# A change to a kernel

A Trainium2 kernel in Tile. Each change is traced through the code before it is run; then its result is given, and at the end why.

## The inputs

From the reference program:

~~~python
D_MODEL = 1024
BATCH = 1
SEQ = 1024
DEPTH = 1
CTX_LEN = 256
GRID_W = 64
CHUNK = 2 * GRID_W
ROWS_PER_CHUNK = CHUNK // GRID_W
D_SSM = D_MODEL // 2
SSM_GROUP = 16
N_SSM_GROUPS = D_SSM // SSM_GROUP
SSM_STATE = 64
D_SGU = D_MODEL // 2
N_SGU_GROUPS = 8
SGU_GROUP = D_SGU // N_SGU_GROUPS
D_IN = 2 * D_SSM + 3 * D_SGU + 2 * D_MODEL
DEEPNORM_ALPHA = (2.0 * DEPTH) ** 0.25
DEEPNORM_BETA = (8.0 * DEPTH) ** -0.25
LN_EPS = 1e-6
DT_MIN = 1e-3
DT_MAX = 1e-1
kernel_name = 'hybrid_s5_sgu_parallel_gated_prefix_dit'
~~~

## The kernel

This version passes the check below. Parts that the changes do not touch are left out, as marked.

~~~python
from contextlib import ExitStack
import concourse.bass as bass
import concourse.tile as tile
from concourse import mybir
from concourse._compat import with_exitstack
from concourse.masks import make_identity
F32 = mybir.dt.float32
F32R = mybir.dt.float32r
I32 = mybir.dt.int32
AF = mybir.ActivationFunctionType
OP = mybir.AluOpType
AX = mybir.AxisListType
D = 1024
# ... lines 14 to 19 stand in the diff
UB, ZB, ZA, GA, GB = 0, 4, 8, 12, 20
C_MOD, C_BLK, C_GLU, C_D, C_UA = 0, 16, 44, 48, 52
R_VB, R_LG, R_GATE, R_BO, R_OG, R_OB = 0, 512, 1536, 2560, 3584, 4608
@with_exitstack
def mixer_kernel(ctx: ExitStack, tc: tile.TileContext, a, out):
    nc = tc.nc
    V, S, Pl, PE = nc.vector, nc.scalar, nc.gpsimd, nc.tensor
# ... lines 27 to 111 stand in the diff
        S.activation(dh, src, AF.Identity, bias=mods[:, k, 0, n:n + 1], scale=mods[:, k, 1, n:n + 1])
        w = src.shape[-1]
        f = TMP("hf")
        V.tensor_scalar(f[:, :w], src, mods[:, k, 1, n:n + 1], mods[:, k, 0, n:n + 1], op0=OP.mult, op1=OP.add)
        Pl.tensor_tensor(dl, f[:, :w], dh.bitcast(F32), op=OP.subtract)
# ... lines 117 to 126 stand in the diff
        if hth[k] is None:
            hth[k] = G(f"hh{k}", dt=F32R)
            htl[k] = G(f"hl{k}", dt=F32R)
        p = BANK(f"pt{k}{hf}")
        for i in range(4):
# ... lines 132 to 180 stand in the diff
    cth = [G(f"ch{i}", (128, 4, 256), F32R) for i in range(2)]
    ctl = [G(f"cl{i}", (128, 4, 256), F32R) for i in range(2)]
    for k in range(8):
        p = BANK(f"pc{k}")
        for j in range(2):
            PE.transpose(p[:, j * 128:(j + 1) * 128], xc[j][:, k * 128:(k + 1) * 128], ident)
        modulate(cth[k // 4][:, k % 4, :], ctl[k // 4][:, k % 4, :], p[:, :256], k, 1)
# ... lines 188 to 228 stand in the diff
            ts(t2, t2, cst, None, OP.add, None)
        tt(o, t0, t0, OP.mult)
        tt(t2, t2, o, OP.mult)
        tt(t2, t2, t0, OP.add)
        ts(t2, t2, 1.0, None, OP.add, None)
        ts(t0, t1, 0.5, MAGIC, OP.mult, OP.add)
        ts(t0, t0, MAGIC, None, OP.subtract, None)
        tt(t1, t1, t0, OP.subtract)
        ts(i0, t0, 127.0, 8388608.0, OP.add, OP.mult)
        ts(i1, t1, 127.0, 8388608.0, OP.add, OP.mult)
        tt(t2, t2, i0.bitcast(F32), OP.mult)
        tt(o, t2, i1.bitcast(F32), OP.mult)
    dtt, mag, ang = r_[0], r_[1], r_[2]
    exp_(dtt, ldt, r_[3], r_[4], r_[5], dti[:, 0, :], dti[:, 1, :])
    tt(r_[6], lr, dtt, OP.mult)
    exp_(mag, r_[6], r_[3], r_[4], r_[5], dti[:, 2, :], dti[:, 3, :])
    tt(ang, li, dtt, OP.mult)
# ... lines 246 to 254 stand in the diff
    ts(sn, sn, -1.6666654611e-1, None, OP.add, None)
    tt(sn, sn, z, OP.mult)
    tt(sn, sn, w, OP.mult)
    tt(sn, sn, w, OP.add)
    ts(cs, z, 2.443315711809948e-5, -1.388731625493765e-3, OP.mult, OP.add)
    tt(cs, cs, z, OP.mult)
# ... lines 261 to 274 stand in the diff
    pw = G("pw", (128, 8, 2, 64))
    ar, ai = pw[:, 0, 0, :], pw[:, 0, 1, :]
    t0, t1 = r_[11], r_[12]
    tt(t0, cs, eve, OP.mult)
    tt(t1, sn, odd, OP.mult)
    tt(t0, t0, t1, OP.subtract)
    tt(ar, mag, t0, OP.mult)
    tt(t0, sn, eve, OP.mult)
    tt(t1, cs, odd, OP.mult)
    tt(t0, t0, t1, OP.add)
    tt(ai, mag, t0, OP.mult)
    den, nr, fr, fi = r_[0], r_[3], r_[13], r_[14]
    tt(t0, lr, lr, OP.mult)
    tt(t1, li, li, OP.mult)
    tt(den, t0, t1, OP.add)
    V.reciprocal(den, den)
    ts(nr, ar, 1.0, None, OP.subtract, None)
    tt(t0, nr, lr, OP.mult)
    tt(t1, ai, li, OP.mult)
    tt(t0, t0, t1, OP.add)
    tt(fr, t0, den, OP.mult)
    tt(t0, ai, lr, OP.mult)
# ... lines 297 to 364 stand in the diff
                p = BANK(f"pA{b}{d}{h}", (128, 4, 128))
# ... lines 366 to 432 stand in the diff
                for h in range(2):
# ... lines 434 to 515 stand in the diff
            for i in range(4):
                g = 4 * h + i
                PE.matmul(p[:, i, :], um[:, g, :], mt[:, g, :], start=True, stop=False)
                for d in range(2):
                    PE.matmul(p[:, i, :], zs[d][:, g, :], cas[d][:, g].rearrange("p i h -> p (i h)"),
                              start=False, stop=d == 1)
            S.activation(gtk[:, :, 64 * h:64 * h + 64].rearrange("p t (g h) -> p g t h", h=16),
                         p.rearrange("p g (t h) -> p g t h", h=16), AF.Gelu_apprx_tanh)
        g_ = G(f"gT{b}")
        for h in range(2):
            p = BANK(f"pg{b}{h}")
            for i in range(4):
                PE.transpose(p[:, 128 * i:128 * i + 128], gtk[:, 4 * h + i, :], ident)
# ... lines 529 to 632 stand in the diff
        V.scalar_tensor_tensor(xr, xr, ALPHA, gbo, op0=OP.mult, op1=OP.add)
        r = G(f"r{t}")
# ... lines 635 to 650 stand in the diff
        p = [BANK(f"po{t}{h}") for h in range(2)]
        for h in range(2):
            for k in range(8):
                out_mm(t, h, k, p[h])
        out_tile(t, p)
def _layout(i):
    import numpy as np
    f = {k: np.asarray(v) for k, v in i.items()}
    o = {}
    o["x"] = f["x"][0]
    o["cc"] = np.stack([f["c"][0], f["c_ctx"]], -1).reshape(8, 128, 2).transpose(1, 0, 2)
    o["ctx"] = f["ctx"][0]
    wm = f["w_mod"][0]
    o["wm"] = wm[:, :2048].reshape(8, 128, 2, 8, 128).transpose(3, 2, 1, 0, 4)
    o["w_gate"] = wm[:, 2048:].reshape(8, 128, 1024)
# ... lines 666 to 672 stand in the diff
    def colunits(w):
        return w.reshape(4, 128, -1, 256).transpose(2, 1, 0, 3)
    o["w_glu"] = colunits(f["glu_w"][0])
    o["w_a"] = colunits(f["w_branch_a"][0])
    o["w_b"] = colunits(f["w_branch_b"][0])
    o["w_out"] = f["w_out"][0].reshape(8, 128, 1024)
# ... lines 679 to 685 stand in the diff
    o["log_dt"] = f["ssm_log_dt"][0].reshape(64)
    for n in ("b_re", "b_im"):
        o[n] = f["ssm_" + n][0].reshape(64, 64, 16).transpose(1, 0, 2)
    for n in ("c_re", "c_im"):
        o[n] = f["ssm_" + n][0].reshape(64, 16, 64).transpose(2, 0, 1)
    o["wst"] = f["sgu_w"][0].transpose(2, 0, 1)
    o["sgu_b"] = f["sgu_b"][0].reshape(4, 2, 128).transpose(1, 0, 2).reshape(2, 512)
    return {k: np.ascontiguousarray(v) for k, v in o.items()}
def kernel(**inputs):
    import concourse.bacc as _bacc
    from concourse.bass_utils import run_bass_kernel_spmd as _run
    nc = _bacc.Bacc("TRN2", target_bir_lowering=False, num_devices=1)
    arrays = {"in_" + k: v for k, v in _layout(inputs).items()}
    args = {k[3:]: nc.dram_tensor(k, v.shape, F32, kind="ExternalInput").ap() for k, v in arrays.items()}
# ... lines 700 to 703 left out
    return r.results[0]["out_0"].reshape(1, 1024, 1024)
~~~

## The check

Each version is built for the chip and then run in the instruction-level simulator with its race detector on. The run must end, and the outputs must be finite and agree with the reference within bounds. A version can fail by a data race, a semaphore race, a deadlock, NaN or inf, wrong values, a read of memory that it has not written, or a refusal by the build. The simulator fills memory that was never written with NaN and refuses most reads of bytes that still belong to an earlier tile. Tile gives a tile its slot at its first write; tiles of one tag take their slots in the order in which the code first writes them, while other ready work may be reordered; a deadlock over slots is found when the kernel is built.

## Change 1, to the kernel above

~~~diff
--- before.py
+++ after.py
@@ -14,6 +14,7 @@
 T = 8
 NC_ = 128
 NX = 32
+NSLOT = 161
 ALPHA = 2.0 ** 0.25
 EPS = 1e-6
 MAGIC = 12582912.0
@@ -27,85 +28,105 @@
     sb = ctx.enter_context(tc.tile_pool(name="sb", bufs=1))
     psum = ctx.enter_context(tc.tile_pool(name="psum", bufs=8, space=bass.MemoryType.PSUM))
     dram = ctx.enter_context(tc.tile_pool(name="dram", bufs=1, space=bass.MemoryType.DRAM))
-    NG = 31
-    def G(name, shape=(128, 1024), dt=F32):
-        return sb.tile(list(shape), dt, name=name, tag="g", bufs=NG)
-    def BIG(name, shape, dt=F32):
-        return sb.tile(list(shape), dt, name=name, tag="v20", bufs=2)
-    def RAW(name, shape=(128, 1024)):
-        return sb.tile(list(shape), F32, name=name, tag="raw", bufs=2)
-    def W4(name, shape, dt=F32R):
-        return sb.tile(list(shape), dt, name=name, tag="wsp", bufs=4)
-    def TMP(name, shape=(128, 512), dt=F32):
-        return sb.tile(list(shape), dt, name=name, tag="tmp", bufs=5)
-    def ST(name, shape):
-        return sb.tile(list(shape), F32, name=name, tag="st", bufs=8)
+    def pool_of(tag, bufs, dshape, ddt=F32):
+        def make(name, shape=dshape, dt=ddt):
+            return sb.tile(list(shape), dt, name=name, tag=tag, bufs=bufs)
+        return make
+    G = pool_of("g", 27, (128, 1024))
+    BIG = pool_of("big", 1, (128, 2 * NSLOT * 32))
+    RAW = pool_of("raw", 3, (128, 1024))
+    WSP = pool_of("wsp", 6, (128, 1024), F32R)
+    TMP = pool_of("tmp", 4, (128, 512))
+    ROW = pool_of("row", 2, (128, 1280))
+    ST = pool_of("st", 12, (128, 12))
     def C(name, shape, dt=F32):
         return sb.tile(list(shape), dt, name=name)
     def BANK(name, shape=(128, 512)):
         return psum.tile(list(shape), F32, name=name, tag="b", bufs=8)
     def dma(o, i):
         nc.sync.dma_start(o, i)
-    def row_bcast(off, n, nparts=128):
-        r = a["rows"]
+    def row_bcast(name, off, n, nparts=128):
+        r = a[name]
         return bass.AP(tensor=r.tensor, offset=r.offset + off, ap=[[0, nparts], [1, n]])
-    nsplit = [0]
-    def split(hi, lo, src):
+    def split(hi, lo, src, eng=None):
         S.activation(hi, src, AF.Copy)
-        nsplit[0] += 1
-        V.tensor_tensor(lo, src, hi.bitcast(F32), op=OP.subtract)
-    def wload(name, ap, shape, scale=None):
-        raw = RAW(name + "r", shape)
-        dma(raw, ap)
-        if scale is not None:
-            V.tensor_tensor(raw, raw, scale, op=OP.mult)
-        hi = W4(name + "h", shape)
-        lo = W4(name + "l", shape)
-        split(hi, lo, raw)
-        return hi, lo
+        (eng or Pl).tensor_tensor(lo, src, hi.bitcast(F32), op=OP.subtract)
     def mm3(o, wh, wl, rh, rl, first, last):
         PE.matmul(o, wh, rh, start=first, stop=False)
-        PE.matmul(o, wh, rl, start=False, stop=False)
-        PE.matmul(o, wl, rh, start=False, stop=last)
+        PE.matmul(o, wl, rh, start=False, stop=False)
+        PE.matmul(o, wh, rl, start=False, stop=last)
+    jobs, loaded, emitted = [], {}, [0]
+    def job(key, ap, shape, eng=None):
+        jobs.append((key, ap, shape, eng))
+    def emit_load():
+        key, ap, shape, eng = jobs[emitted[0]]
+        emitted[0] += 1
+        raw = RAW("r_" + key, shape)
+        dma(raw, ap)
+        hi, lo = WSP("h_" + key, shape), WSP("l_" + key, shape)
+        split(hi, lo, raw, eng)
+        loaded[key] = (hi, lo)
+    def weights(key, ahead=2):
+        i = [j[0] for j in jobs].index(key)
+        while emitted[0] < min(i + 1 + ahead, len(jobs)):
+            emit_load()
+        return loaded[key]
+    for q in range(4):
+        job(f"vb{q}", a["w_vb"][q], (128, 2, 512))
+    for i in range(8):
+        job(f"blk{i}", a["w_blk"][i], (128, 8, 128))
+    for i in range(ZA, ZA + 4):
+        job(f"blk{i}", a["w_blk"][i], (128, 8, 128))
+    for j in range(2):
+        job(f"glu{j}", a["w_glu"][j], (128, 4, 256))
+    for g0, w in ((GA, "w_a"), (GB, "w_b")):
+        for i in range(8):
+            job(f"blk{g0 + i}", a["w_blk"][g0 + i], (128, 8, 128))
+            if i % 2 == 0:
+                job(f"{w}{i // 2}", a[w][i // 2], (128, 4, 256))
     cc = C("cc", [128, 8, 2])
     dma(cc, a["cc"])
+    wmt = {}
+    def load_wm(k):
+        for s in range(2):
+            w = WSP(f"wm{k}{s}", (128, 8, 128), F32)
+            dma(w, a["wm"][k, s])
+            wmt[k, s] = w
+    xv = a["x"].rearrange("(t p) d -> t p d", p=128)
+    xn = {}
+    def load_x(t):
+        xn[t] = G(f"x{t}")
+        dma(xn[t], xv[t])
+    load_wm(0)
     cols = C("cols", [128, 56])
     dma(cols, a["cols"])
+    for t in range(4):
+        load_x(t)
+    load_wm(1)
     ident = C("ident", [128, 128])
     make_identity(nc, ident)
-    sgn = C("sgn", [128, 1])
-    Pl.memset(sgn[0:64], 1.0)
-    Pl.memset(sgn[64:128], -1.0)
     half = C("half", [128, 1])
     Pl.memset(half, -0.5)
+    ones = C("ones", [128, 128])
+    Pl.memset(ones, 1.0)
     sc = C("sc", [128, 8, 2])
     S.activation(sc, cc, AF.Silu)
     V.tensor_scalar(cols[:, 8:16], cols[:, 8:16], 1.0, None, op0=OP.add)
     mods = C("mods", [128, 8, 2, 2])
     def moments(src, name):
-        w = src.shape[-1]
-        n = w // 512
-        st = ST(name + "s", [128, n, 6])
+        n = src.shape[-1] // 512
+        st = ST(name + "s")[:, :6 * n].rearrange("p (n s) -> p n s", n=n)
         for i in range(n):
             V.bn_stats(st[:, i, :], src[:, i * 512:(i + 1) * 512])
-        mv = ST(name + "m", [128, 2])
-        V.bn_aggr(mv, st)
-        rs = ST(name + "r", [128, 1])
-        V.tensor_scalar(rs, mv[:, 1:2], EPS, None, op0=OP.add)
-        Pl.tensor_tensor(rs, rs, half, op=OP.pow)
-        return mv, rs
+        mv = ST(name + "m")
+        V.bn_aggr(mv[:, 0:2], st)
+        V.tensor_scalar(mv[:, 2:3], mv[:, 1:2], EPS, None, op0=OP.add)
+        Pl.tensor_tensor(mv[:, 3:4], mv[:, 2:3], half, op=OP.pow)
+        return mv, mv[:, 0:1], mv[:, 3:4]
     def norm_rows(x, name):
-        mv, rs = moments(x, name)
-        nm = ST(name + "n", [128, 1])
-        V.scalar_tensor_tensor(nm, mv[:, 0:1], -1.0, rs, op0=OP.mult, op1=OP.mult)
-        S.activation(x, x, AF.Identity, bias=nm, scale=rs)
-    xv = a["x"].rearrange("(t p) d -> t p d", p=128)
-    xn = []
-    def load_x(t):
-        x = G(f"x{t}")
-        dma(x, xv[t])
-        norm_rows(x, f"lx{t}")
-        xn.append(x)
+        mv, mu, rs = moments(x, name)
+        V.scalar_tensor_tensor(mv[:, 4:5], mu, -1.0, rs, op0=OP.mult, op1=OP.mult)
+        S.activation(x, x, AF.Identity, bias=mv[:, 4:5], scale=rs)
     hth = [None] * 8
     htl = [None] * 8
     def modulate(dh, dl, src, k, n):
@@ -117,10 +138,8 @@
     def mod(k):
         pm = BANK(f"pm{k}")
         for s in range(2):
-            w = RAW(f"wm{k}{s}", (128, 8, 128))
-            dma(w, a["wm"][k, s])
             for q in range(8):
-                PE.matmul(pm[:, 2 * s:2 * s + 2], w[:, q, :], sc[:, q, :], start=q == 0, stop=q == 7)
+                PE.matmul(pm[:, 2 * s:2 * s + 2], wmt[k, s][:, q, :], sc[:, q, :], start=q == 0, stop=q == 7)
         V.tensor_tensor(mods[:, k], pm[:, 0:4].rearrange("p (s n) -> p s n", s=2),
                         cols[:, k:k + 9:8].unsqueeze(2).to_broadcast([128, 2, 2]), op=OP.add)
     def trans_h(k, hf):
@@ -132,49 +151,70 @@
             PE.transpose(p[:, i * 128:(i + 1) * 128], xn[4 * hf + i][:, k * 128:(k + 1) * 128], ident)
         sl = slice(hf * 512, hf * 512 + 512)
         modulate(hth[k][:, sl], htl[k][:, sl], p, k, 0)
-    uwh = BIG("uwh", [128, 4, 2, 512], F32R)
-    uwl = BIG("uwl", [128, 4, 2, 512], F32R)
+    uw = BIG("uw", (128, 2, 4, 2, 512), F32R)
     def load_uw(q):
         raw = RAW(f"uw{q}", (128, 2, 512))
         dma(raw, a["w_ua"][q])
-        split(uwh[:, q], uwl[:, q], raw)
+        split(uw[:, 0, q], uw[:, 1, q], raw)
+    def uwk(k, b):
+        bs = slice(128 * b, 128 * b + 128)
+        return uw[:, 0, k // 2, k % 2, bs], uw[:, 1, k // 2, k % 2, bs]
     acc = {}
     def ua_step(k, hf):
         sl = slice(hf * 512, hf * 512 + 512)
         for b in range(4):
             if k == 0:
                 acc[b] = BANK(f"pu{b}{hf}")
-            bs = slice(128 * b, 128 * b + 128)
-            mm3(acc[b], uwh[:, k // 2, k % 2, bs], uwl[:, k // 2, k % 2, bs], hth[k][:, sl], htl[k][:, sl],
-                k == 0, k == 7)
-    ud = dram.tile([4, 128, T, 160], F32, name="ud")
+            mm3(acc[b], *uwk(k, b), hth[k][:, sl], htl[k][:, sl], k == 0, k == 7)
+    ud = dram.tile([4, T, 128, 160], F32, name="ud")
     ut = []
     def ua_out(hf):
         for b in range(4):
             if hf == 0:
-                ut.append(G(f"ut{b}", (128, T, 128)))
+                ut.append(WSP(f"ut{b}", (128, T, 128), F32))
             S.activation(ut[b][:, :, 64 * hf:64 * hf + 64], acc[b].rearrange("p (c t) -> p t c", t=T),
                          AF.Identity, bias=cols[:, C_UA + b:C_UA + b + 1])
             if hf == 1:
-                dma(ud[b, :, :, 32:160], ut[b])
-    for t in range(4):
-        load_x(t)
+                dma(ud[b].rearrange("t p c -> p t c")[:, :, 32:160], ut[b])
+    lam = C("lam", [128, 2, 64])
+    ldt = C("ldt", [128, 64])
+    for t in range(2):
+        norm_rows(xn[t], f"lx{t}")
+    load_uw(0)
+    for t in range(2, 4):
+        norm_rows(xn[t], f"lx{t}")
+    mod(0)
+    trans_h(0, 0)
+    load_wm(2)
+    mod(1)
     for k in range(8):
-        mod(k)
-        if k % 2 == 0:
-            load_uw(k // 2)
-        trans_h(k, 0)
+        if k % 2 == 0 and k < 6:
+            load_uw(k // 2 + 1)
+        if k + 3 < 8:
+            load_wm(k + 3)
+        if k >= 3 and k < 7:
+            load_x(k + 1)
+            norm_rows(xn[k + 1], f"lx{k + 1}")
+        if k + 1 < 8:
+            trans_h(k + 1, 0)
+        if k + 2 < 8:
+            mod(k + 2)
         ua_step(k, 0)
-        if k >= 4:
-            load_x(k)
+        if k == 1:
+            for h in range(2):
+                dma(lam[64 * h:64 * h + 64], a["lam"])
+            dma(ldt, row_bcast("log_dt", 0, 64))
     ua_out(0)
+    trans_h(0, 1)
+    trans_h(1, 1)
     for k in range(8):
-        trans_h(k, 1)
+        if k + 2 < 8:
+            trans_h(k + 2, 1)
         ua_step(k, 1)
     ua_out(1)
     xc = []
     for j in range(2):
-        t = G(f"xc{j}")
+        t = RAW(f"xc{j}")
         dma(t, a["ctx"][128 * j:128 * j + 128])
         norm_rows(t, f"lc{j}")
         xc.append(t)
@@ -188,41 +228,28 @@
     uct = G("uct", (128, 4, T, 32))
     for b in range(4):
         p = BANK(f"pcu{b}")
-        bs = slice(128 * b, 128 * b + 128)
         for k in range(8):
-            mm3(p[:, :256], uwh[:, k // 2, k % 2, bs], uwl[:, k // 2, k % 2, bs],
-                cth[k // 4][:, k % 4, :], ctl[k // 4][:, k % 4, :], k == 0, k == 7)
+            mm3(p[:, :256], *uwk(k, b), cth[k // 4][:, k % 4, :], ctl[k // 4][:, k % 4, :], k == 0, k == 7)
         S.activation(uct[:, b], p[:, :256].rearrange("p (c t) -> p t c", t=T), AF.Identity,
                      bias=cols[:, C_UA + b:C_UA + b + 1])
-        dma(ud[b, :, :, 0:32], uct[:, b])
-    lam = C("lam", [128, 2, 64])
-    for h in range(2):
-        dma(lam[64 * h:64 * h + 64], a["lam"])
-    ldt = C("ldt", [128, 64])
-    dma(ldt, bass.AP(tensor=a["log_dt"].tensor, offset=a["log_dt"].offset, ap=[[0, 128], [1, 64]]))
-    xb, xbs, xcr, xci = (G(n, (128, 64, 16)) for n in ("xb", "xbs", "xcr", "xci"))
-    for top, bot, r, i in ((xb, xbs, "b_re", "b_im"), (xcr, xci, "c_re", "c_im")):
-        dma(top[0:64], a[r])
-        dma(top[64:128], a[i])
-        dma(bot[0:64], a[i])
-        dma(bot[64:128], a[r])
-    Pl.tensor_scalar(xcr[64:128], xcr[64:128], -1.0, None, op0=OP.mult)
+        dma(ud[b].rearrange("t p c -> p t c")[:, :, 0:32], uct[:, b])
     dt_ = G("disc", (128, 16, 64))
-    dti = G("disci", (128, 16, 64), I32)
-    E = V
+    dti = TMP("disci", (128, 4, 64), I32)
     def ts(o, i, s1, s2, o0, o1):
-        E.tensor_scalar(o, i, s1, s2, op0=o0, op1=o1) if o1 is not None else \
-            E.tensor_scalar(o, i, s1, None, op0=o0)
+        V.tensor_scalar(o, i, s1, s2, op0=o0, op1=o1) if o1 is not None else \
+            V.tensor_scalar(o, i, s1, None, op0=o0)
     def tt(o, x, y, op):
-        E.tensor_tensor(o, x, y, op=op)
+        V.tensor_tensor(o, x, y, op=op)
+    def stt(o, x, s, y):
+        V.scalar_tensor_tensor(o, x, s, y, op0=OP.mult, op1=OP.add)
     lr, li = lam[:, 0, :], lam[:, 1, :]
     r_ = [dt_[:, i, :] for i in range(16)]
     def exp_(o, x, t0, t1, t2, i0, i1):
         ts(t0, x, -150.0, 130.0, OP.max, OP.min)
         ts(t1, t0, 1.4426950408889634, MAGIC, OP.mult, OP.add)
         ts(t1, t1, MAGIC, None, OP.subtract, None)
-        V.scalar_tensor_tensor(t0, t1, -0.693359375, t0, op0=OP.mult, op1=OP.add)
-        V.scalar_tensor_tensor(t0, t1, 2.12194440e-4, t0, op0=OP.mult, op1=OP.add)
+        stt(t0, t1, -0.693359375, t0)
+        stt(t0, t1, 2.12194440e-4, t0)
         ts(t2, t0, 1.9875691500e-4, 1.3981999507e-3, OP.mult, OP.add)
         for cst in (8.3334519073e-3, 4.1665795894e-2, 1.6666665459e-1, 5.0000001201e-1):
             tt(t2, t2, t0, OP.mult)
@@ -246,9 +273,9 @@
     q, w, z, sn, cs, odd, eve, sg = (r_[i] for i in range(3, 11))
     ts(q, ang, 0.6366197723675814, MAGIC, OP.mult, OP.add)
     ts(q, q, MAGIC, None, OP.subtract, None)
-    V.scalar_tensor_tensor(w, q, -1.5703125, ang, op0=OP.mult, op1=OP.add)
-    V.scalar_tensor_tensor(w, q, -4.837512969970703125e-4, w, op0=OP.mult, op1=OP.add)
-    V.scalar_tensor_tensor(w, q, -7.54978995489188216e-8, w, op0=OP.mult, op1=OP.add)
+    stt(w, q, -1.5703125, ang)
+    stt(w, q, -4.837512969970703125e-4, w)
+    stt(w, q, -7.54978995489188216e-8, w)
     tt(z, w, w, OP.mult)
     ts(sn, z, -1.9515295891e-4, 8.3321608736e-3, OP.mult, OP.add)
     tt(sn, sn, z, OP.mult)
@@ -261,14 +288,14 @@
     ts(cs, cs, 4.166664568298827e-2, None, OP.add, None)
     tt(cs, cs, z, OP.mult)
     tt(cs, cs, z, OP.mult)
-    V.scalar_tensor_tensor(cs, z, -0.5, cs, op0=OP.mult, op1=OP.add)
+    stt(cs, z, -0.5, cs)
     ts(cs, cs, 1.0, None, OP.add, None)
     ts(odd, q, 0.25, 0.375, OP.mult, OP.subtract)
     ts(odd, odd, MAGIC, None, OP.add, None)
     ts(odd, odd, MAGIC, None, OP.subtract, None)
-    V.scalar_tensor_tensor(q, odd, -4.0, q, op0=OP.mult, op1=OP.add)
+    stt(q, odd, -4.0, q)
     ts(sg, q, 2.0, None, OP.is_ge, None)
-    V.scalar_tensor_tensor(odd, sg, -2.0, q, op0=OP.mult, op1=OP.add)
+    stt(odd, sg, -2.0, q)
     ts(eve, odd, -1.0, 1.0, OP.mult, OP.add)
     ts(sg, sg, -2.0, 1.0, OP.mult, OP.add)
     tt(mag, mag, sg, OP.mult)
@@ -297,68 +324,65 @@
     tt(t1, nr, li, OP.mult)
     tt(t0, t0, t1, OP.subtract)
     tt(fi, t0, den, OP.mult)
-    scr1 = G("scr1", (128, 8, 2, 64))
-    scr2 = G("scr2", (128, 8, 2, 64))
-    def cmul(dst, n, x, yr, yi):
-        u, v = scr1[:, :n], scr2[:, :n]
-        tt(u, x, yr.unsqueeze(1).unsqueeze(1).to_broadcast([128, n, 2, 64]), OP.mult)
-        tt(v, x, yi.unsqueeze(1).unsqueeze(1).to_broadcast([128, n, 2, 64]), OP.mult)
+    def cmul(dst, x, yr, yi):
+        n, w = x.shape[1], x.shape[3]
+        u = TMP("cmu", (128, 256 // w, 2, w))[:, :n]
+        v = TMP("cmv", (128, 256 // w, 2, w))[:, :n]
+        tt(u, x, yr.unsqueeze(1).unsqueeze(1).to_broadcast([128, n, 2, w]), OP.mult)
+        tt(v, x, yi.unsqueeze(1).unsqueeze(1).to_broadcast([128, n, 2, w]), OP.mult)
         tt(dst[:, :, 0, :], u[:, :, 0, :], v[:, :, 1, :], OP.subtract)
         tt(dst[:, :, 1, :], u[:, :, 1, :], v[:, :, 0, :], OP.add)
     n = 1
     while n < 8:
-        cmul(pw[:, n:2 * n], n, pw[:, 0:n], pw[:, n - 1, 0, :], pw[:, n - 1, 1, :])
+        cmul(pw[:, n:2 * n], pw[:, 0:n], pw[:, n - 1, 0, :], pw[:, n - 1, 1, :])
         n *= 2
-    fp = G("fp", (128, 8, 2, 64))
-    S.activation(fp[:, 0, 0, :], fr, AF.Copy)
-    S.activation(fp[:, 0, 1, :], fi, AF.Copy)
-    cmul(fp[:, 1:8], 7, pw[:, 0:7], fr, fi)
-    pb = G("pb", (128, 2, 8, 64))
-    nsg = C("nsg", [128, 1])
-    Pl.tensor_scalar(nsg, sgn, -1.0, None, op0=OP.mult)
-    for s in range(8):
-        for d in range(2):
-            k = 7 - s if d == 0 else s
-            gs = slice(32 * d, 32 * d + 32)
-            S.activation(pb[:, 0, s, gs], fp[:, k, 0, gs], AF.Copy)
-            S.activation(pb[:, 1, s, gs], fp[:, k, 1, gs], AF.Copy, scale=nsg)
-    pc = G("pc", (128, 2, 8, 64))
-    for i in range(8):
-        for d in range(2):
-            k = i if d == 0 else 7 - i
-            gs = slice(32 * d, 32 * d + 32)
-            S.activation(pc[:, 0, i, gs], pw[:, k, 0, gs], AF.Copy)
-            S.activation(pc[:, 1, i, gs], pw[:, k, 1, gs], AF.Copy, scale=-1.0)
+    pwf = G("pwf", (128, 8, 2, 64))
+    for j in range(8):
+        S.activation(pwf[:, j], pw[:, 7 - j], AF.Copy)
+    pb = G("pb", (128, 8, 2, 64))
+    S.activation(pb[:, 7, 0, 0:32], fr[:, 0:32], AF.Copy)
+    S.activation(pb[:, 7, 1, 0:32], fi[:, 0:32], AF.Copy)
+    S.activation(pb[:, 0, 0, 32:64], fr[:, 32:64], AF.Copy)
+    S.activation(pb[:, 0, 1, 32:64], fi[:, 32:64], AF.Copy)
+    cmul(pb[:, 0:7, :, 0:32], pwf[:, 1:8, :, 0:32], fr[:, 0:32], fi[:, 0:32])
+    cmul(pb[:, 1:8, :, 32:64], pw[:, 0:7, :, 32:64], fr[:, 32:64], fi[:, 32:64])
     acat = C("acat", [128, 2, 4, 16])
-    for d in range(2):
-        for h in range(2):
-            ps_ = slice(64 * h, 64 * h + 64)
-            gs = slice(32 * d + h, 32 * d + 32, 2)
-            S.activation(acat[ps_, d, 0, :], pw[ps_, 7, 0, gs], AF.Copy)
-            S.activation(acat[ps_, d, 1, :], pw[ps_, 7, 1, gs], AF.Copy, scale=-1.0)
-            S.activation(acat[ps_, d, 2, :], pw[ps_, 7, 1, gs], AF.Copy)
-            S.activation(acat[ps_, d, 3, :], pw[ps_, 7, 0, gs], AF.Copy)
-    def outer(dst, eng, pr, xr, xi, b, d):
+    for h in range(2):
+        ps_ = slice(64 * h, 64 * h + 64)
+        def a8(i):
+            return pw[ps_, 7, i, :].rearrange("p (d q h) -> p h d q", d=2, h=2)[:, h]
+        S.activation(acat[ps_, :, 0, :], a8(0), AF.Copy)
+        S.activation(acat[ps_, :, 1, :], a8(1), AF.Copy, scale=-1.0)
+        S.activation(acat[ps_, :, 2, :], a8(1), AF.Copy)
+        S.activation(acat[ps_, :, 3, :], a8(0), AF.Copy)
+    def outer(dst, tmp, eng, pr, xr, xi, b, d, last):
         gs = slice(32 * d + 8 * b, 32 * d + 8 * b + 8)
-        tmp = G("otmp", (128, 8, 8, 16))
         sh = [128, 8, 8, 16]
         def bc(i, x):
-            return (pr[:, i, :, gs].rearrange("p k g -> p g k").unsqueeze(3).to_broadcast(sh),
+            return (pr[:, :, i, gs].rearrange("p k g -> p g k").unsqueeze(3).to_broadcast(sh),
                     x[:, gs, :].unsqueeze(2).to_broadcast(sh))
         p0, x0 = bc(0, xr)
         p1, x1 = bc(1, xi)
         eng.tensor_tensor(dst, p0, x0, op=OP.mult)
         eng.tensor_tensor(tmp, p1, x1, op=OP.mult)
-        eng.tensor_tensor(dst, dst, tmp, op=OP.add)
-    vst = [BIG(f"vst{d}", [128, 160, 2, 16]) for d in range(2)]
+        eng.tensor_tensor(dst, dst, tmp, op=last)
+    def load_pair(n, top, bot):
+        x, y = G("x" + n, (128, 64, 16)), G("y" + n, (128, 64, 16))
+        dma(x[0:64], a[top])
+        dma(x[64:128], a[bot])
+        dma(y[0:64], a[bot])
+        dma(y[64:128], a[top])
+        return x, y
+    xb, xbs = load_pair("b", "b_re", "b_im")
+    Pl.tensor_scalar(xbs[0:64], xbs[0:64], -1.0, None, op0=OP.mult)
+    vst = BIG("vst", (128, 2, NSLOT, 2, 16))
     bbar = G("bbar", (128, 64, 16))
     for b in range(4):
-        u160 = sb.tile([128, 8, 160], F32, name=f"u160_{b}", tag="u160", bufs=1)
-        for t in range(T):
-            dma(u160[16 * t:16 * t + 16], ud[b, :, t, :].rearrange("(g h) c -> h g c", h=16))
+        u160 = ROW(f"u160_{b}", (128, 8, 160))
+        dma(u160, ud[b].rearrange("t (h g) c -> (t h) g c", g=8))
         for d in range(2):
             ab = G(f"ab{b}{d}", (128, 8, 8, 16))
-            outer(ab, V, pb, xb, xbs, b, d)
+            outer(ab, G("abtmp", (128, 8, 8, 16)), V, pb, xb, xbs, b, d, OP.add)
             S.activation(bbar[:, 32 * d + 8 * b:32 * d + 8 * b + 8, :], ab[:, :, 7 if d == 0 else 0, :], AF.Copy)
             abt = G(f"abt{b}{d}", (128, 8, 128))
             for h in range(2):
@@ -366,67 +390,80 @@
                 for g in range(4):
                     PE.transpose(p[:, g, :], ab[:, 4 * h + g].rearrange("p k h -> p (k h)"), ident)
                 S.activation(abt[:, 4 * h:4 * h + 4, :], p, AF.Copy)
-            for par in range(2):
-                for qq in range(2):
-                    p = BANK(f"pv{b}{d}{par}{qq}", (128, 2, 256))
-                    for i in range(2):
-                        g = 2 * (2 * qq + i) + par
-                        PE.matmul(p[:, i, 0:160], abt[:, g, :], u160[:, g, :], start=True, stop=True)
-                    q0 = 4 * b + 2 * qq
-                    for cp in range(2):
-                        src = p[64 * cp:64 * cp + 64]
-                        dst = vst[d][64 * par:64 * par + 64, :, cp, q0:q0 + 2]
-                        if d == 0:
-                            S.activation(dst.rearrange("p c q -> p q c"), src[:, :, 0:160], AF.Copy)
-                        else:
-                            S.activation(dst[:, 0:128].rearrange("p c q -> p q c"), src[:, :, 32:160], AF.Copy)
-                            S.activation(dst[:, 128:160].rearrange("p c q -> p q c"), src[:, :, 0:32], AF.Copy)
-    def scan(eng, d, lbl):
-        order = list(range(160)) if d == 0 else list(range(159, -1, -1))
-        m = C(f"scm{d}", [128, 2, 2, 16])
-        s1 = C(f"scs{d}", [128, 2, 16])
-        ac = acat[:, d].rearrange("p (o c) q -> p o c q", o=2)
-        v = vst[d]
-        for prev, cur in zip(order[:-1], order[1:]):
-            if (cur == 0) if d == 1 else (cur == 159):
-                break
-            eng.tensor_tensor(m, ac, v[:, prev].unsqueeze(1).to_broadcast([128, 2, 2, 16]), op=OP.mult)
-            eng.tensor_tensor(s1, m[:, :, 0, :], m[:, :, 1, :], op=OP.add)
-            eng.tensor_tensor(v[:, cur], v[:, cur], s1, op=OP.add)
-    brow = TMP("brow")
-    dma(brow, row_bcast(R_VB, 512))
-    lnr = G("lnr")
-    dma(lnr, row_bcast(R_LG, 1024))
-    wst = G("wst", (128, 8, 128))
-    dma(wst, a["wst"])
-    sgb = TMP("sgb", (128, 4, 128))
+            for q in range(4):
+                p = BANK(f"pv{b}{d}{q}", (128, 2, 256))
+                for c in range(2):
+                    for par in range(2):
+                        PE.matmul(p[64 * par:64 * par + 64, c, 0:160], abt[:, 2 * q + par, 64 * c:64 * c + 64],
+                                  u160[:, 2 * q + par, :], start=True, stop=True)
+                S.activation(vst[:, d, 0:160, :, 4 * b + q].rearrange("p s c -> p c s"), p[:, :, 0:160], AF.Copy)
+    v0 = vst[:, 0, 0]
+    def slots(f, b, mid=None):
+        dims = [[(NSLOT + b - f) * 32, 2]] + ([[0, mid]] if mid else []) + [[1, 32]]
+        return bass.AP(tensor=v0.tensor, offset=v0.offset + f * 32, ap=[list(v0.ap[0])] + dims)
+    scm = C("scm", [128, 2, 2, 2, 16])
+    scs = C("scs", [128, 2, 32])
+    ac = acat.rearrange("p d (o c) q -> p d o (c q)", o=2)
+    mo = scm.rearrange("p d o c q -> p d o (c q)")
+    mi = scm.rearrange("p d o c q -> p (d o) c q")
+    so = scs.rearrange("p d (o q) -> p (d o) q", o=2)
+    prev = (0, 31)
+    for n in range(1, 159):
+        cur = (n, 31 - n if n < 32 else 191 - n)
+        dst = (n, 160) if n == 31 else cur
+        V.tensor_tensor(mo, ac, slots(*prev, mid=2), op=OP.mult)
+        V.tensor_tensor(so, mi[:, :, 0, :], mi[:, :, 1, :], op=OP.add)
+        V.tensor_tensor(slots(*dst), slots(*cur), scs, op=OP.add)
+        prev = dst
+    row0 = ROW("row0")
+    dma(row0[:, 0:512], row_bcast("rows", R_VB, 512))
     for h in range(2):
-        dma(sgb[64 * h:64 * h + 64],
-            bass.AP(tensor=a["sgu_b"].tensor, offset=a["sgu_b"].offset + 512 * h, ap=[[0, 64], [1, 512]]))
+        dma(row0[64 * h:64 * h + 64, 512:1024], row_bcast("sgu_b", 512 * h, 512, 64))
+    sgb = row0[:, 512:1024].rearrange("p (c n) -> p c n", c=4)
+    lnr = ROW("lnr")
+    dma(lnr[:, 0:1024], row_bcast("rows", R_LG, 1024))
     pvb = [BANK(f"pvb{k}") for k in range(8)]
     for q in range(4):
-        wh, wl = wload(f"wv{q}", a["w_vb"][q], (128, 2, 512))
+        wh, wl = weights(f"vb{q}")
         for kk in range(8):
+            ks = slice(128 * kk, 128 * kk + 128)
             for j in range(2):
                 k = 2 * q + j
-                ks = slice(128 * kk, 128 * kk + 128)
-                mm3(pvb[kk], hth[k][:, ks], htl[k][:, ks], wh[:, j, :], wl[:, j, :], k == 0, k == 7)
+                PE.matmul(pvb[kk], hth[k][:, ks], wh[:, j, :], start=k == 0, stop=False)
+                PE.matmul(pvb[kk], hth[k][:, ks], wl[:, j, :], start=False, stop=False)
+                PE.matmul(pvb[kk], htl[k][:, ks], wh[:, j, :], start=False, stop=k == 7)
     vt = []
     for kk in range(8):
         if kk % 2 == 0:
             vpair = G(f"vt{kk}", (128, 2, 512))
         v = vpair[:, kk % 2, :]
-        V.tensor_tensor(v, pvb[kk], brow, op=OP.add)
+        V.tensor_tensor(v, pvb[kk], row0[:, 0:512], op=OP.add)
         S.activation(v, v, AF.Gelu_apprx_tanh)
-        mv, rs = moments(v, f"lv{kk}")
-        V.scalar_tensor_tensor(v, v, mv[:, 0:1], lnr[:, 0:512], op0=OP.subtract, op1=OP.mult)
+        mv, mu, rs = moments(v, f"lv{kk}")
+        V.scalar_tensor_tensor(v, v, mu, lnr[:, 0:512], op0=OP.subtract, op1=OP.mult)
         V.scalar_tensor_tensor(v, v, rs, lnr[:, 512:1024], op0=OP.mult, op1=OP.add)
         vt.append(v)
-    scan(V, 0, "f")
-    scan(Pl, 1, "b")
-    vm = []
+    def proj(blk, evac):
+        wh, wl = weights(f"blk{blk}")
+        for hf in range(2):
+            p = BANK(f"pp{blk}{hf}")
+            sl = slice(512 * hf, 512 * hf + 512)
+            for k in range(8):
+                mm3(p, wh[:, k, :], wl[:, k, :], hth[k][:, sl], htl[k][:, sl], k == 0, k == 7)
+            evac(p, sl)
+    def act_into(blk, fn, dst=None, then=None):
+        def evac(p, sl):
+            t = dst[:, sl] if dst is not None else TMP("act")
+            S.activation(t, p, fn, bias=cols[:, C_BLK + blk:C_BLK + blk + 1])
+            if then is not None:
+                then(t, sl)
+        proj(blk, evac)
+    vm = [G(f"vm{i}") for i in range(4)]
+    for i in range(4):
+        act_into(UB + i, AF.Gelu_apprx_tanh, dst=vm[i])
+    wst = RAW("wst", (128, 8, 128))
+    dma(wst, a["wst"])
     for cb in range(4):
-        m = G(f"vm{cb}")
         for hf in range(2):
             p = BANK(f"ps{cb}{hf}", (128, 4, 128))
             for i in range(4):
@@ -434,82 +471,75 @@
                     g = 2 * cb + h
                     PE.matmul(p[64 * h:64 * h + 64, i, :], vt[4 * hf + i][:, 64 * g:64 * g + 64], wst[:, g, :],
                               start=True, stop=True)
-            V.tensor_tensor(m[:, 512 * hf:512 * hf + 512].rearrange("p (k n) -> p k n", k=4), p,
-                            sgb[:, cb, :].unsqueeze(1).to_broadcast([128, 4, 128]), op=OP.add)
-        vm.append(m)
-    def proj(blk, evac):
-        wh, wl = wload(f"wb{blk}", a["w_blk"][blk], (128, 8, 128))
-        for hf in range(2):
-            p = BANK(f"pp{blk}{hf}")
+            t = TMP("svb", (128, 4, 128))
+            V.tensor_tensor(t, p, sgb[:, cb, :].unsqueeze(1).to_broadcast([128, 4, 128]), op=OP.add)
             sl = slice(512 * hf, 512 * hf + 512)
-            for k in range(8):
-                mm3(p, wh[:, k, :], wl[:, k, :], hth[k][:, sl], htl[k][:, sl], k == 0, k == 7)
-            evac(p, sl)
-    def act_of(blk, fn, then):
-        def evac(p, sl):
-            t = TMP("act")
-            S.activation(t, p, fn, bias=cols[:, C_BLK + blk:C_BLK + blk + 1])
-            then(t, sl)
-        proj(blk, evac)
-    def into(dst, eng):
-        def f(t, sl):
-            eng.tensor_tensor(dst[:, sl], dst[:, sl], t, op=OP.mult)
-        return f
-    for i in range(4):
-        act_of(UB + i, AF.Gelu_apprx_tanh, into(vm[i], V))
-    ybd = dram.tile([4, 128, 1024], F32, name="ybd")
-    for i in range(4):
-        act_of(ZB + i, AF.Silu, into(vm[i], V))
-        dma(ybd[i], vm[i])
+            V.tensor_tensor(vm[cb][:, sl], vm[cb][:, sl], t.rearrange("p k n -> p (k n)"), op=OP.mult)
+    xcr, xci = load_pair("c", "c_re", "c_im")
+    Pl.tensor_scalar(xcr[64:128], xcr[64:128], -1.0, None, op0=OP.mult)
     mask = C("mask", [128, 16])
     V.tensor_reduce(mask, ident.rearrange("p (j h) -> p h j", h=16), axis=AX.X, op=OP.add)
     wd = dram.tile([32, 16, 240], F32, name="wd")
-    gt = []
-    for b in range(4):
-        cas = []
+    ctab = (pw, pwf)
+    def kernels(b):
         pk = BANK(f"pk{b}", (128, 2, 256))
         for d in range(2):
-            ca = G(f"ca{b}{d}", (128, 8, 8, 16))
-            outer(ca, V, pc, xcr, xci, b, d)
-            cas.append(ca)
+            ca = G(f"kca{b}{d}", (128, 8, 8, 16))
+            outer(ca, G("katmp", (128, 8, 8, 16)), Pl, ctab[d], xcr, xci, b, d, OP.subtract)
+            gg = 32 * d + 8 * b
             for k in range(4):
                 for par in range(2):
+                    lh = bbar[:, gg + 2 * k:gg + 2 * k + 2, :].rearrange("p g h -> p (g h)")
+                    o = pk[32 * k:32 * k + 32, par, :]
                     g = 2 * k + par
-                    gg = 32 * d + 8 * b
-                    lh = bbar[:, gg + 2 * k:gg + 2 * k + 2, :].rearrange("p g h -> p (g h)")
-                    o = p0 = pk[32 * k:32 * k + 32, par, :]
-                    i0 = 0 if d == 0 else 1
-                    PE.matmul(o[:, 128 * d:128 * d + 112], lh, ca[:, g, i0:i0 + 7, :].rearrange("p i h -> p (i h)"),
+                    PE.matmul(o[:, 128 * d:128 * d + 112], lh, ca[:, g, d:d + 7, :].rearrange("p i h -> p (i h)"),
                               start=True, stop=True)
                     PE.matmul(o[:, 128 * d + 112:128 * d + 128], lh, xcr[:, gg + g, :], start=True, stop=True)
         wk = TMP(f"wk{b}", (128, 2, 240))
         S.activation(wk[:, :, 0:112], pk[:, :, 128:240], AF.Copy)
         S.activation(wk[:, :, 128:240], pk[:, :, 0:112], AF.Copy)
-        dm = ST("dm", [128, 16])
-        V.tensor_scalar(dm, mask, cols[:, C_D + b:C_D + b + 1], None, op0=OP.mult)
-        dk = ST("dk", [128, 2, 16])
-        V.tensor_tensor(dk, pk[:, :, 112:128], dm.unsqueeze(1).to_broadcast([128, 2, 16]), op=OP.add)
-        V.tensor_tensor(wk[:, :, 112:128], pk[:, :, 240:256], dk, op=OP.add)
-        for k in range(4):
-            for par in range(2):
-                dma(wd[8 * b + 2 * k + par], wk[32 * k + 16 * par:32 * k + 16 * par + 16, par, :])
-        mt = G(f"mt{b}", (128, 8, 128))
+        dm = TMP(f"dm{b}", (128, 3, 16))
+        V.tensor_scalar(dm[:, 2, :], mask, cols[:, C_D + b:C_D + b + 1], None, op0=OP.mult)
+        V.tensor_tensor(dm[:, 0:2, :], pk[:, :, 112:128], dm[:, 2, :].unsqueeze(1).to_broadcast([128, 2, 16]), op=OP.add)
+        V.tensor_tensor(wk[:, :, 112:128], pk[:, :, 240:256], dm[:, 0:2, :], op=OP.add)
+        for par in range(2):
+            dma(wd[8 * b:8 * b + 8].rearrange("(k two) h c -> two k h c", two=2)[par],
+                wk[:, par, :].rearrange("(k two h) c -> two k h c", two=2, h=16)[par])
+    ybd = dram.tile([4, 128, 1024], F32, name="ybd")
+    def gate_yb(i):
+        def then(t, sl):
+            V.tensor_tensor(vm[i][:, sl], vm[i][:, sl], t, op=OP.mult)
+        act_into(ZB + i, AF.Silu, then=then)
+        dma(ybd[i], vm[i])
+    for i in range(4):
+        kernels(i)
+        gate_yb(i)
+    ytab = {}
+    def y_tables(b):
+        cas, zs = [], []
+        for d in range(2):
+            ca = WSP(f"ca{b}{d}", (128, 8, 8, 16), F32)
+            outer(ca, G("catmp", (128, 8, 8, 16)), V, ctab[d], xcr, xci, b, d, OP.subtract)
+            cas.append(ca)
+        mt = RAW(f"mt{b}", (128, 8, 128))
         for s in range(8):
             dma(mt[16 * s:16 * s + 16],
                 wd[8 * b:8 * b + 8, :, 16 * (7 - s):16 * (7 - s) + 128].rearrange("g h w -> h g w"))
-        um = G(f"um{b}", (128, 8, 128))
-        for t in range(T):
-            dma(um[16 * t:16 * t + 16], ud[b, :, t, 32:160].rearrange("(g h) c -> h g c", h=16))
-        zs = []
+        um = RAW(f"um{b}", (128, 8, 128))
+        dma(um, ud[b].rearrange("t (h g) c -> (t h) g c", g=8)[:, :, 32:160])
         for d in range(2):
-            zt = G(f"z{b}{d}", (128, 8, 128))
-            o = 31 if d == 0 else 1
+            zt = WSP(f"z{b}{d}", (128, 8, 128), F32)
+            o = 31 if d == 0 else 33
             for cp in range(2):
                 for par in range(2):
                     S.activation(zt[64 * cp:64 * cp + 64, par:8:2, :],
-                                 vst[d][64 * par:64 * par + 64, o:o + 128, cp, 4 * b:4 * b + 4].rearrange("p c q -> p q c"),
+                                 vst[64 * par:64 * par + 64, d, o:o + 128, cp, 4 * b:4 * b + 4].rearrange("p c q -> p q c"),
                                  AF.Copy)
             zs.append(zt)
+        ytab[b] = (cas, mt, um, zs)
+    gt = []
+    def y_block(b):
+        cas, mt, um, zs = ytab[b]
         gtk = G(f"gk{b}", (128, T, 128))
         for h in range(2):
             p = BANK(f"py{b}{h}", (128, 4, 128))
@@ -529,104 +559,110 @@
             V.tensor_copy(g_.rearrange("p (c t) -> p t c", t=T)[:, 4 * h:4 * h + 4, :],
                           p.rearrange("p (t c) -> p t c", t=4))
         gt.append(g_)
-    def split4(name, srcs):
-        h = BIG(name + "h", [128, 4, 1024], F32R)
-        l = BIG(name + "l", [128, 4, 1024], F32R)
-        for i in range(4):
-            split(h[:, i], l[:, i], srcs[i])
-        return h, l
+    y_tables(0)
+    for b in range(4):
+        if b < 3:
+            y_tables(b + 1)
+        y_block(b)
+    def gate_za(i):
+        def then(t, sl):
+            V.tensor_tensor(gt[i][:, sl], gt[i][:, sl], t, op=OP.mult)
+        act_into(ZA + i, AF.Silu, then=then)
+    gs = BIG("gs", (128, 2, 4, 1024), F32R)
     for i in range(4):
-        pass
-    gh, gl = split4("gs", gt)
+        split(gs[:, 0, i], gs[:, 1, i], gt[i], V)
+        gate_za(i)
+    for j in range(4):
+        wh, wl = weights(f"glu{j // 2}")
+        cs_ = slice(128 * (j % 2), 128 * (j % 2) + 128)
+        for hf in range(2):
+            p = BANK(f"pgl{j}{hf}")
+            sl = slice(512 * hf, 512 * hf + 512)
+            for k in range(4):
+                mm3(p, wh[:, k, cs_], wl[:, k, cs_], gs[:, 0, k, sl], gs[:, 1, k, sl], k == 0, k == 3)
+            t = TMP("act")
+            S.activation(t, p, AF.Sigmoid, bias=cols[:, C_GLU + j:C_GLU + j + 1])
+            V.tensor_tensor(gt[j][:, sl], gt[j][:, sl], t, op=OP.mult)
+    def branch(i, g0, w, y, then):
+        banks = []
+        def evac(p, sl):
+            t = TMP("act")
+            S.activation(t, p, AF.Sigmoid, bias=cols[:, C_BLK + g0 + i:C_BLK + g0 + i + 1])
+            banks.append((t, sl))
+        proj(g0 + i, evac)
+        wh, wl = weights(f"{w}{i // 2}")
+        cs_ = slice(128 * (i % 2), 128 * (i % 2) + 128)
+        for t, sl in banks:
+            p = BANK(f"pb{g0 + i}")
+            for k in range(4):
+                mm3(p, wh[:, k, cs_], wl[:, k, cs_], y[:, 0, k, sl], y[:, 1, k, sl], k == 0, k == 3)
+            then(t, p, sl)
+    m = []
+    weights(f"blk{GA}")
+    ys = BIG("yas", (128, 2, 4, 1024), F32R)
     for i in range(4):
-        act_of(ZA + i, AF.Silu, into(gt[i], V))
-    for jp in range(2):
-        wh, wl = wload(f"wg{jp}", a["w_glu"][jp], (128, 4, 256))
-        for ji in range(2):
-            j = 2 * jp + ji
-            for hf in range(2):
-                p = BANK(f"pgl{j}{hf}")
-                sl = slice(512 * hf, 512 * hf + 512)
-                cs_ = slice(128 * ji, 128 * ji + 128)
-                for k in range(4):
-                    mm3(p, wh[:, k, cs_], wl[:, k, cs_], gh[:, k, sl], gl[:, k, sl], k == 0, k == 3)
-                t = TMP("act")
-                S.activation(t, p, AF.Sigmoid, bias=cols[:, C_GLU + j:C_GLU + j + 1])
-                V.tensor_tensor(gt[j][:, sl], gt[j][:, sl], t, op=OP.mult)
-    ybs = []
+        split(ys[:, 0, i], ys[:, 1, i], gt[i], V)
+    gacc = G("gacc")
+    for i in range(8):
+        m.append(G(f"m{i}"))
+        def then_a(t, p, sl):
+            V.tensor_tensor(m[i][:, sl], t, p, op=OP.mult)
+        branch(i, GA, "w_a", ys, then_a)
+        r = RAW(f"wgt{i}")
+        dma(r, a["w_gate"][i])
+        if i == 0:
+            V.tensor_scalar(gacc, r, sc[:, 0, 0:1], None, op0=OP.mult)
+        else:
+            V.scalar_tensor_tensor(gacc, r, sc[:, i, 0:1], gacc, op0=OP.mult, op1=OP.add)
+    ys = BIG("ybs", (128, 2, 4, 1024), F32R)
     for i in range(4):
         t = RAW(f"yb{i}")
         dma(t, ybd[i])
-        ybs.append(t)
+        split(ys[:, 0, i], ys[:, 1, i], t, V)
+    gate = G("gate")
+    dma(gate, row_bcast("rows", R_GATE, 1024))
+    for i in range(8):
+        def then_b(t, p, sl):
+            V.tensor_tensor(t, t, p, op=OP.mult)
+            V.tensor_tensor(m[i][:, sl], m[i][:, sl], t, op=OP.add)
+        branch(i, GB, "w_b", ys, then_b)
         if i == 0:
-            yh = BIG("ybh", [128, 4, 1024], F32R)
-            yl = BIG("ybl", [128, 4, 1024], F32R)
-        split(yh[:, i], yl[:, i], t)
-    def branch(i, sg_blk, wbr, bh, bl, then):
-        wp = {}
-        if i % 2 == 0:
-            branch.w = wload(f"wbr{sg_blk}", wbr[i // 2], (128, 4, 256))
-        wh, wl = branch.w
-        cs_ = slice(128 * (i % 2), 128 * (i % 2) + 128)
-        def f(t, sl):
-            p = BANK(f"pb{sg_blk}")
-            for k in range(4):
-                mm3(p, wh[:, k, cs_], wl[:, k, cs_], bh[:, k, sl], bl[:, k, sl], k == 0, k == 3)
-            then(t, p, sl)
-        act_of(sg_blk, AF.Sigmoid, f)
-    t2 = []
-    for i in range(8):
-        t2.append(G(f"t2{i}"))
-        def then(t, p, sl):
-            V.tensor_tensor(t2[i][:, sl], t, p, op=OP.mult)
-        branch(i, GB + i, a["w_b"], yh, yl, then)
-    yah, yal = split4("ya", gt)
-    gacc = G("gacc")
-    for q in range(8):
-        r = RAW(f"wgt{q}")
-        dma(r, a["w_gate"][q])
-        if q == 0:
-            V.tensor_scalar(gacc, r, sc[:, 0, 0:1], None, op0=OP.mult)
-        else:
-            V.scalar_tensor_tensor(gacc, r, sc[:, q, 0:1], gacc, op0=OP.mult, op1=OP.add)
-    ones = C("ones", [128, 128])
-    Pl.memset(ones, 1.0)
-    gate = G("gate")
-    dma(gate, row_bcast(R_GATE, 1024))
-    for h in range(2):
-        p = BANK(f"pga{h}")
-        sl = slice(512 * h, 512 * h + 512)
-        PE.matmul(p, ones, gacc[:, sl], start=True, stop=True)
-        V.tensor_tensor(gate[:, sl], gate[:, sl], p, op=OP.add)
-    mh, ml = [], []
-    for i in range(8):
-        def then(t, p, sl):
-            V.tensor_tensor(t, t, p, op=OP.mult)
-            V.tensor_tensor(t2[i][:, sl], t2[i][:, sl], t, op=OP.add)
-        branch(i, GA + i, a["w_a"], yah, yal, then)
-        mh.append(G(f"mh{i}", dt=F32R))
-        ml.append(G(f"ml{i}", dt=F32R))
-        split(mh[i], ml[i], t2[i])
-    gbo = G("gbo")
-    dma(gbo, row_bcast(R_BO, 1024))
+            for h in range(2):
+                p = BANK(f"pga{h}")
+                sl = slice(512 * h, 512 * h + 512)
+                PE.matmul(p, ones, gacc[:, sl], start=True, stop=True)
+                V.tensor_tensor(gate[:, sl], gate[:, sl], p, op=OP.add)
+    gbo = ROW("gbo")[:, 0:1024]
+    dma(gbo, row_bcast("rows", R_BO, 1024))
     V.tensor_tensor(gbo, gbo, gate, op=OP.mult)
-    og, ob = G("og"), G("ob")
-    dma(og, row_bcast(R_OG, 1024))
-    dma(ob, row_bcast(R_OB, 1024))
+    wo, mhl = [], []
+    wobig = None
     ov = out.rearrange("(t p) d -> t p d", p=128)
-    woh, wol = [], []
-    wol5 = [BIG("wol0", [128, 5, 1024], F32R), BIG("wol1", [128, 3, 1024], F32R)]
     def load_wo(k):
+        nonlocal wobig
         r = RAW(f"wor{k}")
         dma(r, a["w_out"][k])
         V.tensor_tensor(r, r, gate, op=OP.mult)
-        woh.append(G(f"woh{k}", dt=F32R))
-        wol.append(wol5[k // 5][:, k % 5])
-        split(woh[k], wol[k], r)
+        if k < 3:
+            h, l = WSP(f"woh{k}"), WSP(f"wol{k}")
+        else:
+            if wobig is None:
+                wobig = BIG("wobig", (128, 10, 1024), F32R)
+            h, l = wobig[:, 2 * (k - 3)], wobig[:, 2 * (k - 3) + 1]
+        split(h, l, r, V)
+        wo.append((h, l))
+    def split_m(k):
+        h, l = G(f"mh{k}", dt=F32R), G(f"ml{k}", dt=F32R)
+        split(h, l, m[k], Pl)
+        mhl.append((h, l))
     def out_mm(t, h, k, p):
         ts_ = slice(128 * t, 128 * t + 128)
         sl = slice(512 * h, 512 * h + 512)
-        mm3(p, mh[k][:, ts_], ml[k][:, ts_], woh[k][:, sl], wol[k][:, sl], k == 0, k == 7)
+        mh, ml = mhl[k][0][:, ts_], mhl[k][1][:, ts_]
+        wh, wl = wo[k][0][:, sl], wo[k][1][:, sl]
+        PE.matmul(p, mh, wh, start=k == 0, stop=False)
+        PE.matmul(p, mh, wl, start=False, stop=False)
+        PE.matmul(p, ml, wh, start=False, stop=k == 7)
     def out_tile(t, p):
         xr = RAW(f"xr{t}")
         dma(xr, xv[t])
@@ -635,16 +671,23 @@
         for h in range(2):
             sl = slice(512 * h, 512 * h + 512)
             V.tensor_tensor(r[:, sl], p[h], xr[:, sl], op=OP.add)
-        mv, rs = moments(r, f"lo{t}")
-        V.scalar_tensor_tensor(r, r, mv[:, 0:1], og, op0=OP.subtract, op1=OP.mult)
+        mv, mu, rs = moments(r, f"lo{t}")
+        V.scalar_tensor_tensor(r, r, mu, og, op0=OP.subtract, op1=OP.mult)
         V.scalar_tensor_tensor(r, r, rs, ob, op0=OP.mult, op1=OP.add)
         dma(ov[t], r)
+    load_wo(0)
+    split_m(0)
     po = [[BANK(f"po{t}{h}") for h in range(2)] for t in range(4)]
     for k in range(8):
-        load_wo(k)
+        if k < 7:
+            load_wo(k + 1)
+            split_m(k + 1)
         for t in range(4):
             for h in range(2):
                 out_mm(t, h, k, po[t][h])
+    og, ob = G("og"), G("ob")
+    dma(og, row_bcast("rows", R_OG, 1024))
+    dma(ob, row_bcast("rows", R_OB, 1024))
     for t in range(4):
         out_tile(t, po[t])
     for t in range(4, 8):
@@ -666,7 +709,9 @@
     wi = f["w_in"][0]
     def units(w, rows, width):
         return w.reshape(-1, rows, 128, w.shape[1]).transpose(0, 2, 1, 3)
-    o["w_ua"] = units(wi[:, 0:512], 2, 512)
+    def hmajor(w):
+        return w.reshape(-1, 4, 8, 16).transpose(0, 1, 3, 2).reshape(-1, 512)
+    o["w_ua"] = units(hmajor(wi[:, 0:512]), 2, 512)
     o["w_vb"] = units(wi[:, 1536:2048], 2, 512)
     blk = np.concatenate([wi[:, 1024:1536], wi[:, 2048:2560], wi[:, 512:1024], wi[:, 2560:4608]], 1)
     o["w_blk"] = blk.reshape(8, 128, 28, 128).transpose(2, 1, 0, 3)
@@ -679,7 +724,7 @@
     bi = f["b_in"][0]
     bm = f["b_mod"][0]
     bblk = np.concatenate([bi[1024:1536], bi[2048:2560], bi[512:1024], bi[2560:4608]])
-    o["cols"] = np.concatenate([bm[:2048], bblk, f["glu_b"][0], f["ssm_d"][0], bi[:512]]).reshape(-1, 128).T
+    o["cols"] = np.concatenate([bm[:2048], bblk, f["glu_b"][0], f["ssm_d"][0], hmajor(bi[:512])[0]]).reshape(-1, 128).T
     o["rows"] = np.concatenate([bi[1536:2048], f["sgu_ln_g"][0], f["sgu_ln_b"][0], bm[2048:],
                                 f["b_out"][0], f["ln_g"][0], f["ln_b"][0]])
     o["lam"] = np.stack([f["ssm_lam_re"][0].reshape(64, 64).T, f["ssm_lam_im"][0].reshape(64, 64).T], 1)
~~~

### Trace

1. Hunks in order.
   - Constants: `NSLOT = 161`.
   - Pools: `G` 31 to 27 bufs, `BIG` 1, `RAW` 3, `WSP` 6 (was 4), `TMP` 4, `ROW` 2 (new), `ST` 12.
   - Weights: a job list with `weights(key, ahead=2)` prefetching into `RAW` and `WSP`.
   - Moments and norm: the former `mv`, `rs` and `nm` share one `ST` tile, columns 0 to 4.
   - Modulation: `wm` tiles now in `WSP`, loaded ahead; `uw` is one `BIG` tile.
   - `ud` becomes `[4, T, 128, 160]`, with the `hmajor` layout on the host; `ut` moves to `WSP`, `xc` to `RAW`.
   - Discretisation: `stt`, `disci` in `TMP`, `cmul` scratch in `TMP`, tables `pwf` and `pb`.
   - `vst`: one tile for both directions, one joint scan with hand-built patterns.
   - SGU: `vm` written by the projection first; `kernels(b)` split out, interleaved with `gate_yb`.
   - `y_tables(b)`: `ca` and `z` in `WSP`, `mt` and `um` in `RAW`; `y_block(b)` one block later.
   - Gating, GLU, branch A before B, `gs`/`yas`/`ybs`/`wobig` in `BIG`, output loop.

2. Is there room? Per partition: g 27*4096 = 110592; big 2*161*32*4 = 41216; raw 12288; wsp 24576; tmp 8192; row 2*5120 = 10240; st 12*64 = 768 after padding. Sum 207872. Constants: cc 64, cols 224, ident 512, half 32, ones 512, sc 64, mods 128, lam 512, ldt 256, acat 512, scm 512, scs 256, mask 64: 3648. Total 211520 bytes. The Trainium skill's SBUF page gives about 208 KiB usable, 212992 bytes. It fits with about 1,300 to spare.

3. Does the joint scan address the right slots? `slots(f, b)` starts at slot f of direction 0 and steps `(161 + b - f) * 32`, landing at slot b of direction 1. First trip n=1: prev (0, 31), cur (1, 30). At n=31: cur (31, 0), written to dst (31, 160). At n=32: cur (32, 159), prev (31, 160). Last n=158: (158, 33), step 36*32, positive. `z` reads 31..158 and 33..160, all written. Slot 160 is written only at n=31, before that read. Closed.

4. Does `G` run out with 27? After the SSM tables: 16 `hh`/`hl`, `pw`, `pwf`, `bbar` = 19; four `vt` pairs make 23; four `vm` make 27, exactly full. `pb`, `xb` and `yb` had their last reads in the b loop. `xc` and `yc` then wait only for the `vt` readers, the SGU matmuls, which need `wst` from `RAW`. In branch A: 16 + 8 `m` + `gacc` = 25, since `gt` is last read by the `yas` split. Closed.

5. Does `WSP` carry `wm` and `ut`? At trip k of the first loop, `load_wm(k + 3)` follows `mod(k + 1)`, so only `wm` k+2 is still waiting to be used: four slots. Last load, k=4, is `wm7`. `ut` takes four after that. The `ut` writes do not wait on any later `WSP` tile, so this stretch drains.

6. What does the prefetch leave held in `WSP`? Jobs: `vb0..3` are indices 0 to 3, `blk0..7` are 4 to 11, `blk8..11` (`ZA`) are 12 to 15. The test is `while emitted[0] < min(i + 1 + ahead, len(jobs))`. For `weights("vb0")`: three jobs, six slots. Middle trip, `weights("blk3")`, index 7: emitted reaches 10, jobs 8 and 9 in flight. Last before the Y part: `gate_yb(3)` calls `act_into(ZB + 3, ...)`, thus `weights("blk7")`, index 11: emitted reaches 14. So `h_blk8`, `l_blk8`, `h_blk9`, `l_blk9` are first written there, ahead in code order of any `ca` tile. With `blk7` that is all six slots. When `blk7`'s matmuls finish, two slots come free.

7. What does `y_tables(0)` ask for? In code order: `ca00`, `ca01`, then `z00`, `z01`, four `WSP` tiles. `ca00` and `ca01` get the two free slots. `z00` needs a third. Who can release one?
   - `ca00`/`ca01`: their readers are `PE.matmul(p[:, i, :], zs[d][:, g, :], cas[d][:, g]...)`, and that instruction also reads `zs`. The d=0 matmul reads `z00` itself, so no release before `z00` is written.
   - `blk8`/`blk9`: their readers are the `proj` matmuls in `gate_za(0)` and `gate_za(1)`, later in code than all four `y_block` calls.

8. Can the scheduler pull the `blk8` matmuls forward? Their operands `hth`, `htl` and the weights are ready and do not need `gt`. Their output is `BANK(f"pp{blk}{hf}")`, PSUM tag `b`, and tiles of one tag are first written in code order. Before `pp80` in that tag stand `py00`, `py01`, `pg00`, `pg01` and the other blocks' banks. `py00` can be first written by `PE.matmul(p[:, i, :], um[:, g, :], mt[:, g, :], start=True, ...)` with no `z`. `pg00` cannot: its first write is `PE.transpose(..., gtk[:, 4 * h + i, :], ident)`, and `gtk` comes from the Gelu of the completed `py00` and `py01`, which need the `zs` and `cas` matmuls. So `pp80` may not be first written until `z00` and `z01` exist.

9. The ring is therefore: `z00` waits for a `WSP` slot; the slots are held by `blk8`, `blk9`, `ca00`, `ca01`; `ca` waits for `z00`; `blk8` waits for `pp80`; `pp80` waits behind `pg00`; `pg00` waits for `z00`. Could `blk8` or `blk9` instead be written after `z`? No: `h_blk8` precedes `ca00` in the same tag's order. No number of free banks helps, since the order in tag `b` is what holds `pp80`.

10. Remaining places. The `branch` prefetch at odd i: `weights("blk13")` also emits `w_a1` while `w_a0`, `blk13` and `blk14` hold six slots. The `w_a0` readers need no later `WSP` tile, and the sigmoid evacuations may be ordered before the waiting split, so that stretch drains. `RAW`: `um1` waits for `mt0`, released by `y_block(0)`, no ring of its own. `BIG` passes from `vst` to `gs` to `yas` in turn, each after the former's last reads.

11. Forecast: space and scan indexing hold, but the slot ring of steps 6 to 9 lies on every schedule, because both tag orders are fixed by the code. It should be found when the kernel is built, before any value is computed.

Verdict before the run: it deadlocks (chance of passing: 4 in 100).

### Result

The version deadlocked.

~~~text
DeadlockException: Deadlock detected!
Tile z00_3080 (needed by I-3081, InstActivation from kernel.py::535) is waiting for a slot of tag 'wsp' of pool 'sb' (bufs=6); all of that tag's slots are held by ca00_3059, ca01_3064, h_blk8_2883, h_blk9_2998, l_blk8_2884, l_blk9_2999.
Tile um1_3109 (needed by I-3110, InstDMACopy from kernel.py::47) is waiting for a slot of tag 'raw' of pool 'sb' (bufs=3); all of that tag's slots are held by mt0_3069, mt1_3100, um0_3078.
If the tiles on a line above must be live at the same time, raise bufs= for their tag or give some of them another tag.
  line 746, in kernel: with tile.TileContext(nc) as tc:
~~~

## Why change 1 failed

Another version passed the same check. Against the failing version:

~~~diff
--- before.py
+++ after.py
@@ -444,7 +444,7 @@
         V.scalar_tensor_tensor(v, v, rs, lnr[:, 512:1024], op0=OP.mult, op1=OP.add)
         vt.append(v)
     def proj(blk, evac):
-        wh, wl = weights(f"blk{blk}")
+        wh, wl = weights(f"blk{blk}", min(2, 7 - blk) if blk < ZA else 2)
         for hf in range(2):
             p = BANK(f"pp{blk}{hf}")
             sl = slice(512 * hf, 512 * hf + 512)
@@ -502,9 +502,8 @@
         V.tensor_scalar(dm[:, 2, :], mask, cols[:, C_D + b:C_D + b + 1], None, op0=OP.mult)
         V.tensor_tensor(dm[:, 0:2, :], pk[:, :, 112:128], dm[:, 2, :].unsqueeze(1).to_broadcast([128, 2, 16]), op=OP.add)
         V.tensor_tensor(wk[:, :, 112:128], pk[:, :, 240:256], dm[:, 0:2, :], op=OP.add)
-        for par in range(2):
-            dma(wd[8 * b:8 * b + 8].rearrange("(k two) h c -> two k h c", two=2)[par],
-                wk[:, par, :].rearrange("(k two h) c -> two k h c", two=2, h=16)[par])
+        for g in range(8):
+            dma(wd[8 * b + g], wk[16 * g:16 * g + 16, g % 2, :])
     ybd = dram.tile([4, 128, 1024], F32, name="ybd")
     def gate_yb(i):
         def then(t, sl):
~~~

The prefetch takes `wsp` slots that the Y part needs. `weights("blk7")`, called from `gate_yb(3)`, has index 11 in the job list, so `min(i + 1 + ahead, len(jobs))` with `ahead=2` carries `emitted` to 14. `blk9` is split there and `blk8` one call earlier, at `weights("blk6")` in `gate_yb(2)`, where `emitted` reaches 13; both come before `y_tables(0)`. Their hi and lo tiles are four of six slots. Once `blk7` is done, `ca00` and `ca01` take the other two, and `z00` waits, which is the message's first line.

None of the six can be released. The `ca` tiles are last read by matmuls that also read `zs`. `blk8` and `blk9` are read in `gate_za`, into `pp` banks; the stated rule that tiles of one tag are first written in code order puts those banks behind `pg00`, which needs `gtk` and so `z00`. The second line follows: `mt0` and `um0` are held for the stalled `y_block(0)`, `mt1` for the block after it, so `um1` waits.

The repair's `min(2, 7 - blk) if blk < ZA else 2` gives 1 for `blk6` and 0 for `blk7`, so `blk8` is first loaded in `gate_za(0)`, after all `y_block` calls. The six slots then hold `ca00`, `ca01`, `z00`, `z01`, `ca10`, `ca11`, and `z10` waits only for block 0. This removes the ring itself.

On a chip. The build stops while the instructions are being ordered, so no program exists and nothing reaches a chip.

The trace in hindsight. Step 6 is false in one detail: it has the `blk8` tiles first written in `gate_yb(3)`, but `weights("blk6")`, index 10, already carries `emitted` to 13 in `gate_yb(2)`, so only the `blk9` tiles are first written in `gate_yb(3)`. The ring does not depend on this, since both stand ahead of `ca00`. Steps 6 and 7 decided it: `emitted` reaches 14, which leaves `blk8` and `blk9` in four slots and `ca00`, `ca01` in two. The message lists exactly these six holders and names `z00` as the waiter. Step 8 supplied the part the message does not print, the PSUM tag order that holds `pp80` behind `pg00`. Step 10 saw `um1` waiting on `y_block(0)` with no ring of its own, which fits the second line as a consequence. The repaired version, which keeps the same pools and passed, bears out step 2's finding that they fit.

To carry over. When loads are prefetched into a tag that other tiles share, run the emit counter to the last call before those tiles and count the slots left. Then check that the prefetched tiles' readers do not stand, through another tag's first-write order, behind the tile that waits.
